# A change to a kernel

A Trainium2 kernel in raw Bass. Each change is traced through the code before it is run; then its result is given, and at the end why.

## The inputs

From the reference program:

~~~python
D_MODEL = 1024
BATCH = 1
SEQ = 1024
DEPTH = 2
DEC_BATCH = 8
DEC_SEQ = 8
PAST_LEN = 8192
PAGE_SIZE = 128
N_MIXERS = 2
N_POOL_LAYERS = (DEPTH + 1) // 2
N_GLA_LAYERS = DEPTH // 2
EXPAND = 2
D_INNER = EXPAND * D_MODEL
POOL_WINDOWS = (2, 4, 8, 16)
N_POOL_GROUPS = len(POOL_WINDOWS)
POOL_GROUP = D_INNER // N_POOL_GROUPS
POOL_BUF = max(POOL_WINDOWS) - 1
GLA_HEADS = 4
GLA_DK = D_MODEL // 2
GLA_DV = D_INNER
GLA_HK = GLA_DK // GLA_HEADS
GLA_HV = GLA_DV // GLA_HEADS
GLA_RANK = 16
GLA_GATE_NORM = 16.0
GLA_CHUNK = 32
GLA_IN = 2 * GLA_DK + 2 * GLA_DV + GLA_RANK
EPS = 1e-6
F32 = jnp.float32
kernel_name = 'hybrid_pool_gla_adaln_step'
_drawn_inputs = setup_inputs
def setup_inputs(seed: int = 0) -> dict:
    key = jax.random.key(seed)
    ks = jax.random.split(key, 20)
    nrm = lambda k, s, sc: jax.random.normal(k, s, F32) * sc
    return {
        'x_prompt': nrm(ks[0], (BATCH, SEQ, D_MODEL), 1.0),
        'x_sample': nrm(ks[1], (DEC_BATCH, DEC_SEQ, D_MODEL), 1.0),
        'c_prompt': nrm(ks[2], (BATCH, D_MODEL), 1.0),
        'c_sample': nrm(ks[3], (DEC_BATCH, D_MODEL), 1.0),
        'state_pool': nrm(ks[4], (N_POOL_LAYERS, DEC_BATCH, POOL_BUF, D_INNER), 1.0),
        'state_gla': nrm(ks[5], (N_GLA_LAYERS, DEC_BATCH, GLA_HEADS, GLA_HK, GLA_HV), 1.0),
        'ada_w': nrm(ks[6], (DEPTH, D_MODEL, 3 * D_MODEL), 0.5 * D_MODEL ** -0.5),
        'ada_b': nrm(ks[7], (DEPTH, 3 * D_MODEL), 0.02),
        'norm_g': 1.0 + nrm(ks[8], (DEPTH, D_MODEL), 0.02),
        'pool_w_in': nrm(ks[9], (N_POOL_LAYERS, D_MODEL, 2 * D_INNER), D_MODEL ** -0.5),
        'pool_w_grp': nrm(ks[10], (N_POOL_LAYERS, N_POOL_GROUPS, POOL_GROUP, POOL_GROUP), POOL_GROUP ** -0.5),
        'pool_scale': 1.0 + nrm(ks[11], (N_POOL_LAYERS, D_INNER), 0.02),
        'pool_w_out': nrm(ks[12], (N_POOL_LAYERS, D_INNER, D_MODEL), D_INNER ** -0.5),
        'gla_w_in': nrm(ks[13], (N_GLA_LAYERS, D_MODEL, GLA_IN), D_MODEL ** -0.5),
        'gla_w_gate_up': nrm(ks[14], (N_GLA_LAYERS, GLA_RANK, GLA_DK), GLA_RANK ** -0.5),
        'gla_b_gate': nrm(ks[15], (N_GLA_LAYERS, GLA_DK), 0.1),
        'gla_norm_g': 1.0 + nrm(ks[16], (N_GLA_LAYERS, GLA_DV), 0.02),
        'gla_w_out': nrm(ks[17], (N_GLA_LAYERS, GLA_DV, D_MODEL), GLA_DV ** -0.5),
        'final_g': 1.0 + nrm(ks[18], (D_MODEL,), 0.02),
    }
def setup_inputs(seed=0):
    import zlib
    import numpy as np
    out = dict(_drawn_inputs(seed))
    spreads = {}
    factors = {'pool_scale': 8.0, 'gla_norm_g': 8.0, 'final_g': 2.896}
    for name, (base, spread) in spreads.items():
        noise = np.random.default_rng([zlib.crc32(name.encode()), seed]).standard_normal(out[name].shape)
        drawn = base * np.exp(spread * noise) if base else spread * noise
        out[name] = __import__('jax').numpy.asarray(drawn.astype(out[name].dtype))
    for name, factor in factors.items():
        out[name] = (out[name] * factor).astype(out[name].dtype)
    return out
~~~

## The kernel

This version passes the check below. Parts that the changes do not touch are left out, as marked.

~~~python
import concourse.bass as bass
from concourse import mybir
from contextlib import ExitStack
P = 128
D = 1024
DI = 2048
KD = D // P
NG = 4
GW = DI // NG
KG = GW // P
TP = 1024
NB = 8
TS = 8
NS = NB * TS
T = TP + NS
BUF = 15
SEG = BUF + TS
WE = BUF + TP + NB * SEG
# ... lines 19 to 21 left out
SUP = 4 * CH
NSUP = TP // SUP
# ... lines 24 to 26 left out
NT = [(0, 364), (364, 362), (726, 362)]
# ... lines 28 to 41 left out
        self.unit, self.slot, self.names, self.after = {}, {}, [], []
        self.set, self.place, self.in_set = [], [], [0, 0]
# ... lines 44 to 53 left out
        self.units, self.slots = len(self.set), len(self.names)
def trunk(nc, x_prompt, x_sample, c_prompt, c_sample, state_pool, state_gla, ada_w, ada_b, norm_g,
# ... lines 56 to 61 left out
    PP, GP = Plan(POOL_PLAN), Plan(GLA_PLAN)
    ctx = ExitStack()
    with ctx:
        def sb(name, shape, dt=f32, stack=ctx):
            return stack.enter_context(nc.sbuf_tensor(name, shape, dt))
        ident = sb("ident", [P, P])
        ones = sb("ones", [P, P])
# ... lines 69 to 77 left out
        x_cols = sb("x_cols", [P, NSUP + 2])
        xT = sb("xT", [P, KD, T])
# ... lines 80 to 83 left out
        G = sb("G", [P, WE + 1])
        PQ = sb("PQ", [P, 2560])
        SZ = sb("SZ", [P, T])
# ... lines 87 to 103 left out
        S = sb("S", [P, GW])
        qd = sb("qd", [P, SUP])
        qs = sb("qs", [P, SUP])
        ks = sb("ks", [P, SUP])
# ... lines 108 to 126 left out
        h_hi = sb("h_hi", [P, KD, T], f32r)
        h_lo = sb("h_lo", [P, KD, T], f32r)
# ... lines 129 to 149 left out
        s1 = PQ[:, 0:WE]
# ... lines 151 to 158 left out
        ht = [PQ[:, 0:TP], PQ[:, TP:2 * TP]]
        hto = [G[:, 0:TP], oT[:].rearrange("p k t -> p (k t)")[:, 3 * D:3 * D + TP]]
        hs = PQ[:, 2 * TP:2 * TP + KD * NS].rearrange("p (k t) -> p k t", k=KD)
        sq_sum = G[:, 0:T]
        sq_part = [PQ[:, i * T:(i + 1) * T] for i in range(2)]
# ... lines 164 to 168 left out
        rstd = SZ
# ... lines 170 to 173 left out
        psA = ctx.enter_context(nc.psum_tensor("psA", [P, 3, 512], f32))
        psB = ctx.enter_context(nc.psum_tensor("psB", [P, 3, 512], f32))
        ps = [psA, psB]
        psX = ctx.enter_context(nc.psum_tensor("psX", [P, 2, 512], f32))
        X = [psX[:, i, :] for i in range(2)]
# ... lines 179 to 184 left out
        ada0_loaded = [[sem(f"ada0_loaded{i}_{half}") for half in range(2)] for i in range(6)]
# ... lines 186 to 189 left out
        x_diag, x_rows_done, x_rstd = sem("x_diag"), sem("x_rows_done"), sem("x_rstd")
        mod_done, mod_ready, gate_ready = sem("mod_done"), sem("mod_ready"), sem("gate_ready")
        mod_rows_done, mod_rows_out = sem("mod_rows_done"), sem("mod_rows_out")
        x_done, x_part, acc_done = sem("x_done"), sem("x_part"), sem("acc_done")
        sq_ready, sq_last_ready, ss_done = sem("sq_ready"), sem("sq_last_ready"), sem("ss_done")
        ht_ready, hhi_ready, h_ready, hs_ready, hshi_ready = (sem("ht_ready"), sem("hhi_ready"), sem("h_ready"),
# ... lines 196 to 202 left out
        class Stream:
            def __init__(self, tag):
# ... lines 205 to 207 left out
                self.unit_done = sem(f"{tag}_unit_done")
                self.evac = [sem(f"{tag}_evac{i}") for i in range(2)]
                self.act_ready = sem(f"{tag}_gated")
        L0, L1 = Stream("pool"), Stream("gla")
# ... lines 212 to 235 left out
        def units(plan, g, n):
# ... lines 237 to 239 left out
        def token_parts():
            return [(0, 0, 0, 364), (1, 364, 0, 362), (2, 726, 0, N2P)]
# ... lines 242 to 245 left out
        def split_slot(lay, plan, eng, g, j):
            before = plan.after[j - 2] if j >= 2 else plan.after[j - 2] - plan.units
            eng.wait_ge(lay.unit_done, units(plan, g, before))
            eng.wait_ge(lay.w_loaded[j % 2], 16 * (plan.slots // 2) * g + 16 * (j // 2 + 1))
            nc.scalar.activation(w_hi[:, j % 2, :], stage[:, j % 2, :], ACT.Copy).then_inc(lay.hi_done, 1)
        def lo_slots(lay, plan, eng, g, j):
            eng.wait_ge(lay.hi_done, g * plan.slots + j + 1)
            nc.gpsimd.tensor_tensor(w_lo[:, j % 2, :], stage[:, j % 2, :], w_hi[:, j % 2, :].bitcast(f32),
                                    ALU.subtract).then_inc(lay.lo_done, 1)
        def slot_free(lay, plan, g, j, eng):
            wait_apart(eng, lay.lo_done, g * plan.slots + j + 1)
        def root(act, src):
            nc.scalar.activation(x_cols[:, 0:NSUP], src[:, 0:NSUP], ACT.Sqrt, bias=eps[:, 0:1], scale=1.0 / D)
# ... lines 259 to 268 stand in the diff
                act.wait_ge(x_loaded[s], 16)
                if i >= 2:
                    act.wait_ge(x_squared, i - 1)
                nc.scalar.activation(w_hi[0:n, i % 2, :], xrow[s][0:n, :], ACT.Square,
                                     accum_out=x_cols[0:n, s:s + 1]).then_inc(x_squared, 1)
                if i == 3:
                    act.wait_ge(vT_done, 1)
                    nc.scalar.activation(vecT[:], X[1][:, 0:NVEC], ACT.Copy).then_inc(vec_ready, 1)
            act.wait_ge(x_squared, NSUP + 1)
            root(act, x_cols)
            rstd_out(act, 0)
        def squares_between(act):
            for m in range(KD - 1):
                act.wait_ge(x_done, m + 1)
# ... lines 283 to 288 stand in the diff
                act.wait_ge(*((x_part, t + 1) if t < 2 else (x_done, KD)))
                nc.scalar.activation(sq_part[1][:, n0:n0 + w], xT[:, KD - 1, n0:n0 + w],
                                     ACT.Square).then_inc(sq_last_ready, 1)
        def add_squares(dve, m):
            dve.wait_ge(sq_ready, m + 1)
# ... lines 294 to 328 stand in the diff
                dve.wait_ge(hhi_ready, KD * r + k + 1)
                nc.vector.scalar_tensor_tensor(
                    out=h_lo[:, k, 0:TP], in0=ht[(k // 2) % 2], scalar=mod[:, k, 0:1],
                    in1=h_hi[:, k, 0:TP].bitcast(f32), op0=ALU.add, op1=ALU.subtract).then_inc(h_ready, 1)
# ... lines 333 to 341 stand in the diff
                sh_s = mod[:, k0:k1, 1:NC_].unsqueeze(3).broadcast_to([P, k1 - k0, NB, TS])
                r_s = rstd[:, TP:T].rearrange("p (b t) -> p b t", b=NB).unsqueeze(1)\
                    .broadcast_to([P, k1 - k0, NB, TS])
                x_s = xT[:, k0:k1, TP:T].rearrange("p k (b t) -> p k b t", b=NB)
                h4 = hs[:, k0:k1, :].rearrange("p k (b t) -> p k b t", b=NB)
                done = 3 * (2 * r + n)
                nc.vector.tensor_tensor(h4, x_s, r_s, ALU.mult).then_inc(hs_ready, 1)
                dve.wait_ge(hs_ready, done + 1)
                nc.vector.tensor_tensor(h4, h4, a_s, ALU.mult).then_inc(hs_ready, 1)
                dve.wait_ge(hs_ready, done + 2)
                nc.vector.tensor_tensor(h4, h4, sh_s, ALU.add).then_inc(hs_ready, 1)
            def samples_low(n):
                k0, k1 = hs_parts[n]
                dve.wait_ge(hshi_ready, 2 * r + n + 1)
                nc.vector.tensor_tensor(h_lo[:, k0:k1, TP:T], hs[:, k0:k1, :], h_hi[:, k0:k1, TP:T].bitcast(f32),
                                        ALU.subtract).then_inc(hs_low_ready, 1)
            for k in range(0, KD, 2):
                if k in before:
# ... lines 360 to 369 stand in the diff
                pool.wait_ge(hfull_ready, 4 * r + k // 2 + 1)
                nc.gpsimd.tensor_tensor(h_lo[:, k, 0:TP], hto[(k // 2) % 2], h_hi[:, k, 0:TP].bitcast(f32),
                                        ALU.subtract).then_inc(h_odd_ready, 1)
        def h_scalar(act, r, mod, before):
            for k in range(KD):
                if k in before:
                    before[k]()
                act.wait_ge(ht_ready, KD * r + k + 1)
                src = (hto if k % 2 else ht)[(k // 2) % 2]
                nc.scalar.activation(h_hi[:, k, 0:TP], src, ACT.Identity, bias=mod[:, k, 0:1]).then_inc(hhi_ready, 1)
                if k % 2:
                    act.wait_ge(hhi_ready, KD * r + k + 1)
                    nc.scalar.activation(src, src, ACT.Identity, bias=mod[:, k, 0:1]).then_inc(hfull_ready, 1)
                if k % 4 == 1:
                    k0, k1 = hs_parts[k // 4]
                    act.wait_ge(hs_ready, 3 * (2 * r + k // 4) + 3)
                    nc.scalar.activation(h_hi[:, k0:k1, TP:T], hs[:, k0:k1, :], ACT.Copy).then_inc(hshi_ready, 1)
        def h_piece(pe, lay, plan, r, name, ks):
            u = plan.unit[name]
            if ks[0] == 0:
                set_ready(pe, lay, plan, 0, u)
# ... lines 391 to 407 stand in the diff
        def product(pe, p, u, kt, weight, act_hi, act_lo, before_k=None):
            for k in range(kt):
                if before_k:
                    before_k(k)
                last = product_step(p, u, k, kt, weight, act_hi, act_lo)
            return last
        def w8(w, k):
            return w[:, k * P:(k + 1) * P]
        def w4(half):
            return lambda w, k: w[:, k * 256 + half * P:k * 256 + half * P + P]
        def slot_ready(pe, lay, plan, g, name):
            pe.wait_ge(lay.lo_done, g * plan.slots + plan.slot[name] + 3)
        def set_ready(pe, lay, plan, g, u):
            pe.wait_ge(lay.evac[plan.set[u]], g * plan.in_set[plan.set[u]] + plan.place[u] + 1)
        def project(pe, lay, plan, g, name, within={}):
            u = plan.unit[name]
            set_ready(pe, lay, plan, g, u)
# ... lines 425 to 432 stand in the diff
                    slot_ready(pe, lay, plan, g, name)
                product(pe, plan.slot[name] % 2, plan.set[u], KG, w4(half), a_hi, a_lo,
                        before_k=lambda k: pe.wait_ge(ready, g * KG + k + 1)).then_inc(lay.unit_done, 1)
        def add_branch(dve, lay, plan, g, name, mod, chain, last_group):
            for half in range(2):
                m = int(name[1]) + half
                u = plan.unit[name] + half
                src = ps[plan.set[u]]
                dve.wait_ge(lay.unit_done, units(plan, g, u + 1))
                nc.vector.tensor_tensor(gs_tmp[:].rearrange("p (b t) -> p b t", b=NB),
                                        src[:, 2, N2P:N2P + NS].rearrange("p (b t) -> p b t", b=NB),
                                        mod[:, 16 + m, 1:NC_].unsqueeze(2).broadcast_to([P, NB, TS]),
                                        ALU.mult).then_inc(chain_v, 1)
                chain[0] += 1
                for t, n0, _, w in token_parts():
                    last = nc.vector.scalar_tensor_tensor(
                        out=xT[:, m, n0:n0 + w], in0=src[:, t, 0:w], scalar=mod[:, 16 + m, 0:1],
# ... lines 450 to 452 left out
                last.then_inc(lay.evac[plan.set[u]], 1)
                dve.wait_ge(chain_v, chain[0])
                nc.vector.tensor_tensor(xT[:, m, TP:T], xT[:, m, TP:T], gs_tmp[:], ALU.add).then_inc(chain_v, 1)
# ... lines 456 to 459 left out
        def gate_tile(dve, lay, plan, g, i, chain):
            u = plan.unit[f"Z{i}"]
            dve.wait_ge(lay.evac[plan.set[u]], evacs(plan, g, u))
            nc.vector.tensor_tensor(oT[:, i, :], oT[:, i, :], SZ[:], ALU.mult).then_inc(chain_v, 1)
# ... lines 464 to 468 left out
            nc.vector.tensor_tensor(a_lo[:, i, :], oT[:, i, :], a_hi[:, i, :].bitcast(f32),
                                    ALU.subtract).then_inc(lay.act_ready, 1)
            dve.wait_ge(lay.act_ready, g * KG + i + 1)
        def add_head(dve, g, name, chain):
            for half in range(2):
                m = int(name[1]) + half
                u = GP.unit[name] + half
                src, row = ps[GP.set[u]], scaled[half]
                dve.wait_ge(L1.unit_done, units(GP, g, u + 1))
                nc.vector.tensor_tensor(row[:, TP:T].rearrange("p (b t) -> p b t", b=NB),
                                        src[:, 2, N2P:N2P + NS].rearrange("p (b t) -> p b t", b=NB),
                                        mods[1][:, 16 + m, 1:NC_].unsqueeze(2).broadcast_to([P, NB, TS]),
                                        ALU.mult).then_inc(chain_v, 1)
# ... lines 482 to 487 left out
                nc.vector.tensor_tensor(row[:, TP:T], row[:, TP:T], rms_row[:, TP:T], ALU.mult).then_inc(chain_v, 1)
                chain[0] += 1
                dve.wait_ge(chain_v, chain[0])
                nc.vector.tensor_tensor(xT[:, m, :], xT[:, m, :], row, ALU.add).then_inc(L1.evac[GP.set[u]], 1)
                dve.wait_ge(L1.evac[GP.set[u]], evacs(GP, g, u))
        def silu_out(act, lay, plan, g, i):
            u = plan.unit[f"Z{i}"]
            act.wait_ge(lay.unit_done, units(plan, g, u + 1))
            if i:
                act.wait_ge(lay.act_ready, g * KG + i)
            for t, (n0, w) in enumerate(NT):
                last = nc.scalar.activation(SZ[:, n0:n0 + w], ps[plan.set[u]][:, t, 0:w], ACT.Silu)
            last.then_inc(lay.evac[plan.set[u]], 1)
# ... lines 501 to 509 left out
        def _(sp):
            for s in x_order:
                n = P if s < NSUP else NS
                src = x_prompt[0, s * P:(s + 1) * P, :] if s < NSUP else x_sample.rearrange("b t n -> (b t) n")
                if s == 4:
                    sp.wait_ge(vT_done, 1)
                sp.dma_start(xrow[s][0:n, :], src).then_inc(x_loaded[s], 16)
            def load_ada0(i, q):
                dst = ada0[i] if i < 4 else ada0_gate[:, i - 4, :, :]
                for half in range(2):
                    k = slice(4 * half, 4 * half + 4)
                    sp.dma_start(dst[:, k, :], ada_v[0][:, k, q * 512:(q + 1) * 512])\
                        .then_inc(ada0_loaded[i][half], 16)
            def load_first(i):
                sp.dma_start(stage[:, i, :].rearrange("p (k n) -> p k n", k=KD), w_in0[:, :, i * P:(i + 1) * P])\
                    .then_inc(L0.w_loaded[i], 16)
# ... lines 526 to 533 left out
            def pool_loads(g, first):
                def load(j):
# ... lines 536 to 538 left out
                    dst = stage[:, j % 2, :]
                    if name[0] in "UZ":
                        src = w_in0[:, :, ds(g * GW + (DI if name[0] == "Z" else 0) + i * P, P)]
                        dst = dst.rearrange("p (k n) -> p k n", k=KD)
                    else:
                        src = (w_grp if name[0] == "G" else w_out0)[:, ds(g * KG, KG), i * P:(i + 2) * P]
                        dst = dst.rearrange("p (k n) -> p k n", k=KG)
                    sp.dma_start(dst, src).then_inc(L0.w_loaded[j % 2], 16)
# ... lines 547 to 566 left out
            sp.wait_ge(mini_free, 1 + MINIS * NG)
            for i in range(2):
                sp.wait_ge(tail_stored[i], 32 + 64 * NG)
# ... lines 570 to 573 left out
            with sp.Fori(0, NG) as g:
# ... lines 575 to 583 left out
                def load(j):
                    slot_free(L1, GP, g, j, sp)
                    name = GP.names[j]
                    dst = stage[:, j % 2, :]
                    if name[0] == "O":
                        i = int(name[1])
                        src = w_out1[:, ds(g * KG, KG), i * P:(i + 2) * P]
                        dst = dst.rearrange("p (k n) -> p k n", k=KG)
                    else:
# ... lines 593 to 595 left out
                        src = w_in1[:, :, ds(col, P)]
                        dst = dst.rearrange("p (k n) -> p k n", k=KD)
                    sp.dma_start(dst, src).then_inc(L1.w_loaded[j % 2], 16)
# ... lines 599 to 622 left out
            sp.wait_ge(L1.act_ready, KG * NG)
            sp.dma_start(g_rows[:], final_g.unsqueeze(0).broadcast_to([P, D])).then_inc(g_rows_loaded, 16)
            for i in range(4):
                sp.wait_ge(s0_stored[i], 16 * (1 + 2 * NG))
            sp.wait_ge(S_stored, 16 * (1 + NG))
            for s in range(NSUP + 1):
                n = P if s < NSUP else NS
                sp.wait_ge(y_evac, s + 1)
                dst = y_prompt[0, s * P:(s + 1) * P, :] if s < NSUP else y_sample.rearrange("b t n -> (b t) n")
                sp.dma_start(dst, y_rows[0:n, s, :]).then_inc(y_stored, 16)
# ... lines 633 to 635 left out
        def _(pool):
# ... lines 637 to 647 left out
            pool.memset(ones[:], 1.0).then_inc(ident_ready, 1)
# ... lines 649 to 681 left out
            pool.sem_inc(L0.lo_done, 2)
            lo_slots(L0, PP, pool, 0, 0)
            lo_slots(L0, PP, pool, 0, 1)
            h_pool(pool, 0, 0, KD)
            for j in range(2, PP.slots):
                lo_slots(L0, PP, pool, 0, j)
            with pool.Fori(1, NG) as g:
                for j in range(PP.slots):
                    lo_slots(L0, PP, pool, g, j)
            pool.wait_ge(L0.lo_done, 2 + NG * PP.slots)
            pool.sem_inc(L1.lo_done, 2)
            pool.wait_ge(wgl_hi, 1)
# ... lines 694 to 702 stand in the diff
                    lo_slots(L1, GP, pool, g, j)
                wait_apart(pool, L1.unit_done, units(GP, g, GP.unit["V0"] + 1))
                pool.memset(Kp[:], 0.0).then_inc(kp_zero, 1)
                def scale_kp(s):
                    pool.wait_ge(kp_exp, g * NSUP + s + 1)
                    for b in range(4):
                        last = pool.tensor_tensor(Kp[:, b, 0:CH * (b + 1)], Kp[:, b, 0:CH * (b + 1)],
                                                  kT[:, s * SUP:s * SUP + CH * (b + 1)], ALU.mult)
# ... lines 711 to 737 left out
        def _(act):
            act.dma_start(c_rows[0:1, :], c_prompt).then_inc(c_loaded, 16)
            act.dma_start(c_rows[1:NC_, :], c_sample).then_inc(c_loaded, 16)
            for lo, src in ((V_ADAB, ada_b.rearrange("l (m p) -> (l m) p", p=P)),
# ... lines 742 to 746 left out
                act.dma_start(vec_rows[lo:lo + src.shape[0], :], src).then_inc(vec_loaded, 16)
            act.wait_ge(cT_done, 1)
            nc.scalar.activation(csT[:, 0:KD * NC_], X[0][:, 0:KD * NC_], ACT.Silu).then_inc(cs_ready, 1)
# ... lines 750 to 772 left out
            def pool_group(g, first):
                def u_out(i):
                    u = PP.unit[f"U{i}"]
                    act.wait_ge(L0.unit_done, units(PP, g, u + 1))
# ... lines 777 to 779 left out
                    nc.scalar.activation(seg[:, :, 0:BUF], X[0][:, 0:NB * BUF].rearrange("p (b r) -> p b r", b=NB),
                                         ACT.Copy).then_inc(hist_evac, 1)
# ... lines 782 to 787 left out
                    nc.scalar.activation(tail[:, NS:NS + BUF], ps[PP.set[u]][:, 2, N2P - BUF:N2P], ACT.Copy)\
                        .then_inc(L0.evac[PP.set[u]], 1)
                def ada_row(a, mini):
# ... lines 791 to 793 left out
                    nc.scalar.activation(mod_row[:], X[1][:, P:2 * P], ACT.Copy).then_inc(mini_free, 1)
# ... lines 795 to 798 left out
                def tail_store(i):
# ... lines 800 to 803 left out
                    nc.scalar.activation(tail_out[:, i % 2, :], X[1][0:NS + BUF, 0:P], ACT.Copy).then_inc(mini_free, 1)
# ... lines 805 to 819 left out
                for j, name in enumerate(PP.names):
                    if name[0] == "U":
                        u_out(int(name[1]))
                    if name[0] == "Z":
                        silu_out(act, L0, PP, g, int(name[1]))
                    if j + 2 < PP.slots:
                        split_slot(L0, PP, act, g, j + 2)
                    if j in extra:
                        extra[j]()
            pool_group(0, True)
            with act.Fori(1, NG) as g:
                pool_group(g, False)
            act.wait_ge(wgl_loaded, 16)
# ... lines 833 to 845 stand in the diff
            def head(g, first):
                def copy_out(name, dst, scale=1.0, wait=None):
                    u = GP.unit[name]
                    act.wait_ge(L1.unit_done, units(GP, g, u + 1))
                    if wait:
                        wait()
                    for t, (n0, w) in enumerate(NT):
                        last = nc.scalar.activation(dst[:, n0:n0 + w], ps[GP.set[u]][:, t, 0:w], ACT.Copy, scale=scale)
                    last.then_inc(L1.evac[GP.set[u]], 1)
                if not first:
                    split_slot(L1, GP, act, g, 0)
                    split_slot(L1, GP, act, g, 1)
                copy_out("Q", qT[:], scale=float(P) ** -0.5)
                split_slot(L1, GP, act, g, 2)
                copy_out("K", kT[:])
                split_slot(L1, GP, act, g, 3)
                u = GP.unit["LG"]
                act.wait_ge(L1.unit_done, units(GP, g, u + 1))
# ... lines 864 to 908 left out
                def ksT_out(s):
# ... lines 910 to 912 left out
                    nc.scalar.activation(ksT[:, s % 2, :], ps[1][:, 1, 0:P], ACT.Copy).then_inc(ksT_ready, 1)
                def o_out(s):
                    if s < NSUP:
                        act.wait_ge(o_done, g * NSUP + s + 1)
                        src, c = ps[1][:, 0, :], slice(s * SUP, (s + 1) * SUP)
                    else:
                        act.wait_ge(smp_o_done, g + 1)
                        src, c = X[0][:, 256:512], slice(TP, T)
                    if s >= 2:
                        act.wait_ge(oms_done, g * (NSUP + 1) + s - 1)
                    nc.scalar.activation(sqo[s % 2][:, 0:src.shape[1]], src, ACT.Square).then_inc(osq_ready, 1)
                    nc.scalar.activation(oT[:, :, c], src.rearrange("p (e t) -> p e t", e=KG), ACT.Copy)\
                        .then_inc(o_evac if s < NSUP else smp_o_evac, 1)
                def gate_in(i):
                    u = GP.unit[f"Z{i}"]
                    act.wait_ge(L1.unit_done, units(GP, g, u + 1))
# ... lines 929 to 933 left out
                def high(i):
                    act.wait_ge(gated, g * KG + i + 1)
                    nc.scalar.activation(a_hi[:, i, :], oT[:, i, :], ACT.Copy).then_inc(gated_hi, 1)
# ... lines 937 to 939 left out
                nc.scalar.activation(ksT_s[:], ps[1][:, 1, 0:P], ACT.Copy).then_inc(smp_ksT, 1)
# ... lines 941 to 956 left out
                nc.scalar.activation(smp_rows, X[1], ACT.Copy).then_inc(smp_rows_out, 1)
# ... lines 958 to 971 left out
                act.wait_ge(L1.unit_done, units(GP, g, u + 1))
# ... lines 973 to 992 left out
        def _(dve):
# ... lines 994 to 1002 left out
            for i, s in enumerate(x_order):
                n = P if s < NSUP else NS
                dve.wait_ge(xT_done, i + 1)
                nc.vector.tensor_copy(xT[:, :, s * P:s * P + n],
                                      ps[i % 2][:, 0:2, :].rearrange("p a (k t) -> p (a k) t", k=4)[:, :, 0:n])\
# ... lines 1008 to 1011 left out
            def mod_part(part, half, m):
                bias = vecT[:, V_ADAB + m:V_ADAB + m + 4].unsqueeze(2).broadcast_to([P, 4, NC_])
                c = half * 4 * NC_
                return nc.vector.tensor_tensor(mods[0][:, m:m + 4, :],
                                               X[0][:, c:c + 4 * NC_].rearrange("p (m c) -> p m c", c=NC_),
                                               bias, ALU.add)
            def shift_scale(part):
                dve.wait_ge(mod_done, part + 1)
                mod_part(part, 0, 4 * part)
# ... lines 1021 to 1027 stand in the diff
            mod_part(2, 1, 20).then_inc(gate_ready, 1)
            dve.wait_ge(gate_ready, 1)
            dve.wait_ge(hs_low_ready, 2)
            link(nc.vector.memset(G[:, 0:BUF], 0.0))
            chain_restart()
            dve.sem_inc(pooled, 1)
            def pool_group(g, last_group):
                chain[0] = 0
                def pool_tile(i):
                    u = PP.unit[f"U{i}"]
                    dve.wait_ge(L0.evac[PP.set[u]], evacs(PP, g, u))
                    link(nc.vector.tensor_tensor(s1[:, 1:WE], G[:, 1:WE], G[:, 0:WE - 1], ALU.add))
                    src, dst, have = s1, s2, 1
                    for k in range(3):
# ... lines 1042 to 1047 left out
                        src, dst, have = dst, src, lo
# ... lines 1049 to 1067 left out
                for m in range(KG):
                    u = PP.unit["G01"] + m
                    dve.wait_ge(L0.unit_done, units(PP, g, u + 1))
# ... lines 1071 to 1073 left out
                    last.then_inc(L0.evac[PP.set[u]], 1)
                for i in range(KG):
                    if i == 0:
                        dve.wait_ge(L0.evac[PP.set[PP.unit["G23"] + 1]], evacs(PP, g, PP.unit["G23"] + 1))
                    gate_tile(dve, L0, PP, g, i, chain)
                for name in ("O01", "O23", "O45"):
                    add_branch(dve, L0, PP, g, name, mods[0], chain, last_group)
                if last_group:
                    dve.wait_ge(mini_free, 1 + MINIS * NG)
# ... lines 1083 to 1085 left out
                        add_squares(dve, m)
                add_branch(dve, L0, PP, g, "O67", mods[0], chain, last_group)
                chain_restart()
            with dve.Fori(0, NG - 1) as g:
                pool_group(g, False)
            pool_group(NG - 1, True)
# ... lines 1092 to 1098 stand in the diff
                last = nc.vector.tensor_copy(glT[32 * t:32 * t + 2 * RANK, 0:w], gl_out[t][0:2 * RANK, 0:w])
            last.then_inc(gl_ready, 1)
            link(nc.vector.memset(G[NS:P, TP:T], 0.0))
            link(nc.vector.memset(qd_cols[:], 0.0))
            link(nc.vector.memset(att_s[:], 0.0))
            link(nc.vector.memset(att[:], 0.0))
            chain_restart()
            with dve.Fori(0, NG) as g:
# ... lines 1107 to 1110 left out
                link(nc.vector.tensor_scalar(L[:], L[:], 1.0 / 16.0, None, ALU.mult))
                for s in range(NSUP):
                    c = slice(s * SUP, (s + 1) * SUP)
                    nc.vector.tensor_tensor_scan(L[:, c], ones[:, 0:SUP], L[:, c], 0.0, ALU.mult, ALU.add)
# ... lines 1115 to 1118 left out
                def v_rows(i):
                    u = GP.unit[f"VT{i}"]
                    dve.wait_ge(L1.unit_done, units(GP, g, u + 1))
# ... lines 1122 to 1137 left out
                def scale_qk(s):
                    c = slice(s * SUP, (s + 1) * SUP)
                    dve.wait_ge(qd_exp, g * NSUP + s + 1)
                    nc.vector.tensor_tensor(qd[:], qd[:], qT[:, c], ALU.mult).then_inc(qd_ready, 1)
                    dve.wait_ge(ks_exp, g * NSUP + s + 1)
                    nc.vector.tensor_tensor(ks[:], ks[:], kT[:, c], ALU.mult).then_inc(ks_ready, 1)
                def scale_qs(s):
                    dve.wait_ge(qs_exp, g * NSUP + s + 1)
                    nc.vector.tensor_tensor(qs[:], qs[:], qT[:, s * SUP:(s + 1) * SUP], ALU.mult).then_inc(qs_ready, 1)
# ... lines 1147 to 1152 left out
                def state(s):
                    if s == 0:
                        dve.wait_ge(S_stored, g * 16 + 16)
                        dve.wait_ge(upd_done, g * NSUP + s + 1)
                        nc.vector.tensor_copy(S[:], ps[1][:, 2, :]).then_inc(S_ready, 1)
                    else:
                        dve.wait_ge(upd_done, g * NSUP + s + 1)
                        dve.wait_ge(S_ready, g * NSUP + s)
                        nc.vector.scalar_tensor_tensor(out=S[:], in0=S[:], scalar=dec[:, s:s + 1], in1=ps[1][:, 2, :],
                                                       op0=ALU.mult, op1=ALU.add).then_inc(S_ready, 1)
# ... lines 1163 to 1169 left out
                def sample_state(b):
                    dve.wait_ge(smp_upd, g * NB + b + 1)
                    nc.vector.scalar_tensor_tensor(
                        out=v[:, b, :], in0=v[:, b, :], scalar=dec[:, NSUP + b:NSUP + b + 1], in1=ps[1][:, 2, :],
                        op0=ALU.mult, op1=ALU.add).then_inc(s0_ready, 1)
                def gate_product(i):
                    u = GP.unit[f"Z{i}"]
                    dve.wait_ge(L1.evac[0], evacs(GP, g, u))
                    nc.vector.scalar_tensor_tensor(out=oT[:, i, :], in0=oT[:, i, :],
                                                   scalar=vecT[:, ds(g * KG + (V_GN + i), 1)], in1=szT[i],
                                                   op0=ALU.mult, op1=ALU.mult).then_inc(gated, 1)
                def low(i):
                    for b in range(4):
                        if i == 0:
                            dve.wait_ge(s0_stored[b], g * 32 + 32)
                    if i >= 1:
                        for b in {1: (4,), 2: (5, 6), 3: (7,)}[i]:
                            dve.wait_ge(s0_stored[b % 4], g * 32 + 48)
                    dve.wait_ge(gated_hi, g * KG + i + 1)
                    nc.vector.tensor_tensor(a_lo[:, i, :], oT[:, i, :], a_hi[:, i, :].bitcast(f32),
                                            ALU.subtract).then_inc(L1.act_ready, 1)
# ... lines 1191 to 1201 left out
                nc.vector.tensor_tensor(ks_s[:], ks_s[:], kT[:, TP:T], ALU.mult).then_inc(smp_ready, 1)
# ... lines 1203 to 1240 left out
                nc.vector.tensor_scalar(rms_diag[0:NS, TP:T], ident[0:NS, 0:NS], rms_cols[0:NS, NSUP:NSUP + 1], None,
                                        ALU.mult).then_inc(odiag_ready, 1)
# ... lines 1243 to 1256 left out
            for s in range(NSUP + 1):
# ... lines 1258 to 1261 left out
                nc.vector.scalar_tensor_tensor(out=y_rows[0:n, s, :], in0=ps_y[s % 3][0:n].rearrange("p a n -> p (a n)"),
                                               scalar=y_rms[0:n, s:s + 1], in1=g_rows[0:n, :], op0=ALU.mult,
                                               op1=ALU.mult).then_inc(y_evac, 1)
        @block.tensor
        def _(pe):
# ... lines 1267 to 1272 left out
            for i, s in enumerate(x_order):
# ... lines 1274 to 1281 left out
                if i == 2:
                    pe.wait_ge(vec_loaded, 16 * 6)
                    nc.tensor.transpose(X[1][:, 0:NVEC], vec_rows, ident[0:NVEC, 0:NVEC]).then_inc(vT_done, 1)
# ... lines 1285 to 1299 left out
            def mod_project(i):
# ... lines 1301 to 1303 left out
                src = ada0[i] if i < 4 else ada0_gate[:, i - 4]
# ... lines 1305 to 1311 left out
            pe.sem_inc(L0.unit_done, 3)
            def start_sets(lay):
                pe.sem_inc(lay.evac[0], 1)
                pe.sem_inc(lay.evac[1], 1)
            start_sets(L0)
            pe.sem_inc(L1.unit_done, 3)
# ... lines 1318 to 1332 left out
            piece("U0", (2, 3))
            piece("U1", (2, 3))
            piece("U0", (4, 5))
            mod_project(4)
            mod_project(5)
            piece("U0", (6, 7))
# ... lines 1339 to 1345 stand in the diff
                    nc.tensor.transpose(X[0][:, 0:NB * BUF], hist[:, i % 2, :], ident[0:NB * BUF, 0:NB * BUF])\
                        .then_inc(hist_T, 1)
                def ada_turn():
                    return nc.tensor.matmul(X[1][:, 2 * P:2 * P + NC_], mod_row[:], sel[:], start=True, stop=True)
                def ada_mini(a, mini):
                    wait_apart(pe, mini_free, g * MINIS + mini + 1)
# ... lines 1352 to 1354 left out
                    for k in range(KD):
                        rows = slice(CG * (k % 4), CG * (k % 4) + CG)
                        last = nc.tensor.matmul(X[1][rows, P:2 * P], csT[:, k * NC_:k * NC_ + CG], ada_stage[:, k, :], start=(k < 4),
                                                stop=(k >= 4))
                    last.then_inc(mini_done, 1)
                def tail_mini(i):
                    u = PP.unit[f"U{i}"]
                    wait_apart(pe, L0.evac[PP.set[u]], evacs(PP, g, u))
# ... lines 1363 to 1365 left out
                    nc.tensor.transpose(X[1][0:NS + BUF, 0:P], tail[:], ident[:]).then_inc(mini_done, 1)
                if first:
# ... lines 1368 to 1373 left out
                for name in PP.names[2 if first else 0:]:
                    if name[0] == "U":
                        i = int(name[1])
                        within = {6: lambda: hist_mini(i)}
                        if first:
                            within[4] = lambda: tail_mini(i - 2)
                        project(pe, L0, PP, g, name, within)
                    elif name[0] == "Z":
                        project(pe, L0, PP, g, name)
# ... lines 1383 to 1389 stand in the diff
                    if (3 if first else 1) <= j <= 4:
                        tail_mini(j - 1)
                    if 5 <= j <= 9:
                        ada_mini(j - 4, j)
                    if j == 10:
# ... lines 1395 to 1403 stand in the diff
            early("Q", (0, 1))
            early("K", (0, 1))
            early("Q", (2, 3))
            early("K", (2, 3))
            early("Q", (4, 5))
# ... lines 1409 to 1412 left out
            for t, (n0, width) in enumerate(NT):
                if t == 2:
                    pe.wait_ge(L1.evac[0], evacs(GP, 0, GP.unit["Q"]))
                for k in range(KD):
                    for pas, a in enumerate((h_hi, h_lo)):
                        last = nc.tensor.matmul(gl_out[t][0:2 * RANK, 0:width], w_gl_hl[:, k, :], a[:, k, n0:n0 + width],
# ... lines 1419 to 1421 left out
            def head(g, first):
                def v_transpose(i):
                    u = GP.unit[f"VT{i}"]
                    src = GP.unit[f"V{i}"]
                    set_ready(pe, L1, GP, g, u)
                    pe.wait_ge(L1.evac[GP.set[src]], evacs(GP, g, src))
# ... lines 1428 to 1433 left out
                    last.then_inc(L1.unit_done, 1)
                def log_decay():
# ... lines 1436 to 1442 left out
                    last.then_inc(L1.unit_done, 1)
                filled = [0]
                def fill(n):
                    for f in range(filled[0], filled[0] + n):
# ... lines 1447 to 1452 left out
                        if k == KD - 1:
                            last.then_inc(L1.unit_done, 1)
# ... lines 1455 to 1466 left out
                def key_rows(s):
# ... lines 1468 to 1472 left out
                    nc.tensor.transpose(ps[1][:, 1, 0:P], ks[:], ident[:]).then_inc(kT_done, 1)
                def output(s):
# ... lines 1475 to 1477 left out
                    for e in range(KG):
                        last = nc.tensor.matmul(ps[1][:, 0, e * P:(e + 1) * P], v[:, s, e * P:(e + 1) * P],
                                                att[:, s % 2, :], start=(e == 0), stop=(s == 0 and e == KG - 1),
                                                skip_group_check=True)
# ... lines 1482 to 1504 left out
                def sample_inter(b0):
                    for b in (b0, b0 + 1):
                        pe.wait_ge(s0_loaded[b % 4], g * 32 + (b // 4) * 16 + 16)
                        first = b < 4
# ... lines 1509 to 1523 left out
                def sample_out():
                    pe.wait_ge(smp_attr, g + 1)
                    for e in range(KG):
                        for part in (att_hi, att_lo):
                            nc.tensor.matmul(X[0][:, 256 + e * NS:256 + (e + 1) * NS], v_s[:, e * P:(e + 1) * P],
                                             part[:], start=(e == 0 and part is att_hi), stop=False,
                                             skip_group_check=True)
# ... lines 1531 to 1535 left out
                def mean_square(s):
                    n = P if s < NSUP else NS
                    pe.wait_ge(osum_ready, g * (NSUP + 1) + s + 1)
                    nc.tensor.matmul(X[0][0:n, P + s:P + s + 1], sqo[s % 2][:, 0:n], ones[:, 0:1], start=False,
                                     stop=True, skip_group_check=True).then_inc(oms_done, 1)
# ... lines 1541 to 1577 left out
                pe.sem_inc(L1.unit_done, 1)
# ... lines 1579 to 1586 left out
                last.then_inc(L1.unit_done, 1)
# ... lines 1588 to 1593 left out
                last.then_inc(L1.unit_done, 1)
# ... lines 1595 to 1630 left out
~~~

## The check

Each version is built for the chip and then run in the instruction-level simulator with its race detector on. The run must end, and the outputs must be finite and agree with the reference within bounds. A version can fail by a data race, a semaphore race, a deadlock, NaN or inf, wrong values, a read of memory that it has not written, or a refusal by the build. The simulator fills memory that was never written with NaN and refuses most reads of bytes that still belong to an earlier tile. The race detector takes semaphore waits and drains, with what follows from them, as order. Queue order serves between TensorE's matmuls and transposes, except in the row-tile case below; on another engine it does not order a compute instruction's write after an earlier compute instruction's read, whatever the distance. It also counts as data races, when nothing orders them, two engines on one PSUM bank and 32-partition quadrant, reads included; two matmuls from different row tiles of one tiling mode into one bank and quadrant; and two Pool instructions in which different Q7 cores both read or both write the same 16 partitions, the cores being counted from each operand's start partition. A wait on an engine's compute instruction covers its earlier compute instructions. Most reads of SBUF or PSUM bytes last written under another tensor's name are refused, padding included.

## Change 1, to the kernel above

~~~diff
--- before.py
+++ after.py
@@ -259,10 +259,9 @@
             nc.scalar.activation(x_cols[0:NS, NSUP:NSUP + 1], src[0:NS, NSUP:NSUP + 1], ACT.Sqrt,
                                  bias=eps[0:NS, 0:1], scale=1.0 / D).then_inc(x_std, 1)
         def rstd_out(act, r):
-            act.wait_ge(x_rows_done, r + 1)
             for t, (n0, w) in enumerate(NT):
-                last = nc.scalar.activation(rstd[:, n0:n0 + w], ps[1][:, t, 0:w], ACT.Copy)
-            last.then_inc(x_rstd, 1)
+                act.wait_ge(x_rows_done, 3 * r + t + 1)
+                nc.scalar.activation(rstd[:, n0:n0 + w], ps[1][:, t, 0:w], ACT.Copy).then_inc(x_rstd, 1)
         def squares_first(act):
             for i, s in enumerate(x_order):
                 n = P if s < NSUP else NS
@@ -283,6 +282,9 @@
                 if m >= 3:
                     act.wait_ge(acc_done, m - 2)
                 nc.scalar.activation(sq_part[m % 2] if m else sq_sum, xT[:, m, :], ACT.Square).then_inc(sq_ready, 1)
+                if m == KD - 3:
+                    act.wait_ge(L0.unit_done, 3 + NG * PP.units - 2)
+                    split_slot(L1, GP, act, 0, 0)
         def squares_last(act):
             act.wait_ge(acc_done, KD - 3)
             for t, (n0, w) in enumerate(NT):
@@ -294,35 +296,39 @@
             if m >= 2:
                 dve.wait_ge(acc_done, m - 1)
             nc.vector.tensor_tensor(sq_sum, sq_sum, sq_part[m % 2], ALU.add).then_inc(acc_done, 1)
-        def norm_sums(pe):
-            for i, src in enumerate((sq_sum, sq_part[0], sq_part[1])):
-                if i == 0:
-                    pe.wait_ge(acc_done, KD - 3)
-                if i == 1:
-                    pe.wait_ge(sq_ready, KD - 1)
-                for s in range(NSUP + 1):
-                    n = P if s < NSUP else NS
-                    if i == 2:
-                        pe.wait_ge(sq_last_ready, 1 if s < 2 else 2 if s < 5 else 3)
-                    last = nc.tensor.matmul(X[0][0:n, s:s + 1], src[:, s * P:s * P + n], ones[:, 0:1],
-                                            start=(i == 0 and s == 0), stop=(i == 2), skip_group_check=True)
-            last.then_inc(ss_done, 1)
+        def norm_sum(pe, i):
+            src = (sq_sum, sq_part[0], sq_part[1])[i]
+            if i == 0:
+                pe.wait_ge(acc_done, KD - 3)
+            if i == 1:
+                pe.wait_ge(sq_ready, KD - 1)
+            for s in range(NSUP + 1):
+                n = P if s < NSUP else NS
+                if i == 2:
+                    pe.wait_ge(sq_last_ready, 1 if s < 2 else 2 if s < 5 else 3)
+                last = nc.tensor.matmul(X[0][0:n, s:s + 1], src[:, s * P:s * P + n], ones[:, 0:1],
+                                        start=(i == 0 and s == 0), stop=(i == 2), skip_group_check=True)
+            if i == 2:
+                last.then_inc(ss_done, 1)
+        diag_parts = ((0, 3), (3, 6), (6, NSUP))
         def rstd_diag(dve, r, diag):
             dve.wait_ge(x_std, r + 1)
             nc.vector.reciprocal(x_cols[:, 0:NSUP], x_cols[:, 0:NSUP])
             nc.vector.reciprocal(x_cols[0:NS, NSUP:NSUP + 1], x_cols[0:NS, NSUP:NSUP + 1]).then_inc(x_inverse, 1)
             nc.vector.memset(diag[NS:P, TP:T], 0.0)
             dve.wait_ge(x_inverse, r + 1)
-            nc.vector.tensor_tensor(diag[:, 0:TP].rearrange("p (s t) -> p s t", s=NSUP),
-                                    ident[:].unsqueeze(1).broadcast_to([P, NSUP, P]),
-                                    x_cols[:, 0:NSUP].unsqueeze(2).broadcast_to([P, NSUP, P]), ALU.mult)
+            for s0, s1 in diag_parts:
+                nc.vector.tensor_tensor(diag[:, s0 * P:s1 * P].rearrange("p (s t) -> p s t", s=s1 - s0),
+                                        ident[:].unsqueeze(1).broadcast_to([P, s1 - s0, P]),
+                                        x_cols[:, s0:s1].unsqueeze(2).broadcast_to([P, s1 - s0, P]),
+                                        ALU.mult).then_inc(x_diag, 1)
             nc.vector.tensor_scalar(diag[0:NS, TP:T], ident[0:NS, 0:NS], x_cols[0:NS, NSUP:NSUP + 1], None,
                                     ALU.mult).then_inc(x_diag, 1)
         def rstd_rows(pe, r, diag):
-            pe.wait_ge(x_diag, r + 1)
             for t, (n0, w) in enumerate(NT):
-                last = nc.tensor.matmul(ps[1][:, t, 0:w], ones[:], diag[:, n0:n0 + w], start=True, stop=True)
-            last.then_inc(x_rows_done, 1)
+                pe.wait_ge(x_diag, 4 * r + (1, 2, 4)[t])
+                nc.tensor.matmul(ps[1][:, t, 0:w], ones[:], diag[:, n0:n0 + w], start=True, stop=True)\
+                    .then_inc(x_rows_done, 1)
         hs_parts = ((0, 4), (4, 8))
         def h_vector(dve, r, mod, before):
             def low(k):
@@ -333,9 +339,17 @@
             def scaled_x(k):
                 if k >= 4:
                     dve.wait_ge(h_odd_ready if k % 2 else h_ready, 4 * r + k // 2 - 1)
-                nc.vector.scalar_tensor_tensor(
-                    out=(hto if k % 2 else ht)[(k // 2) % 2], in0=xT[:, k, 0:TP],
-                    scalar=mod[:, 8 + k, 0:1], in1=rstd[:, 0:TP], op0=ALU.mult, op1=ALU.mult).then_inc(ht_ready, 1)
+                dst = (hto if k % 2 else ht)[(k // 2) % 2]
+                if k == 0:
+                    for t, n0, _, w in token_parts():
+                        dve.wait_ge(x_rstd, 3 * r + t + 1)
+                        last = nc.vector.scalar_tensor_tensor(
+                            out=dst[:, n0:n0 + w], in0=xT[:, k, n0:n0 + w], scalar=mod[:, 8 + k, 0:1],
+                            in1=rstd[:, n0:n0 + w], op0=ALU.mult, op1=ALU.mult)
+                    last.then_inc(ht_ready, 1)
+                else:
+                    nc.vector.scalar_tensor_tensor(out=dst, in0=xT[:, k, 0:TP], scalar=mod[:, 8 + k, 0:1],
+                                                   in1=rstd[:, 0:TP], op0=ALU.mult, op1=ALU.mult).then_inc(ht_ready, 1)
             def samples(n):
                 k0, k1 = hs_parts[n]
                 a_s = mod[:, 8 + k0:8 + k1, 1:NC_].unsqueeze(3).broadcast_to([P, k1 - k0, NB, TS])
@@ -360,10 +374,9 @@
                     before[k]()
                 scaled_x(k)
                 scaled_x(k + 1)
+                low(k)
                 if k % 4 == 0:
                     samples(k // 4)
-                low(k)
-                if k % 4 == 0:
                     samples_low(k // 4)
         def h_pool(pool, r, k0, k1):
             for k in range(k0 + 1, k1, 2):
@@ -391,17 +404,20 @@
                 slot_ready(pe, lay, plan, 0, name)
             for k in ks:
                 pe.wait_ge(h_odd_ready if k % 2 else h_ready, 4 * r + k // 2 + 1)
+                last = product_step(plan.slot[name] % 2, plan.set[u], k, KD, w8, h_hi, h_lo, (0, 1))
+            for k in ks:
                 pe.wait_ge(hs_low_ready, 2 * r + k // 4 + 1)
-                last = product_step(plan.slot[name] % 2, plan.set[u], k, KD, w8, h_hi, h_lo)
+                last = product_step(plan.slot[name] % 2, plan.set[u], k, KD, w8, h_hi, h_lo, (2,))
             if ks[-1] == KD - 1:
                 last.then_inc(lay.unit_done, 1)
         def mod_finish(dve, r, mod, k0, k1):
             g_b = vecT[:, V_NG + 8 * r + k0:V_NG + 8 * r + k1].unsqueeze(2).broadcast_to([P, k1 - k0, NC_])
             nc.vector.scalar_tensor_tensor(out=mod[:, 8 + k0:8 + k1, :], in0=mod[:, 8 + k0:8 + k1, :], scalar=1.0,
                                            in1=g_b, op0=ALU.add, op1=ALU.mult).then_inc(mod_ready, 1)
-        def product_step(p, u, k, kt, weight, act_hi, act_lo):
+        def product_step(p, u, k, kt, weight, act_hi, act_lo, parts=(0, 1, 2)):
             for pas, (w, a) in enumerate(((w_hi, act_hi), (w_hi, act_lo), (w_lo, act_hi))):
-                for t, (n0, width) in enumerate(NT):
+                for t in parts:
+                    n0, width = NT[t]
                     last = nc.tensor.matmul(ps[u][:, t, 0:width], weight(w[:, p, :], k), a[:, k, n0:n0 + width],
                                             start=(k == 0 and pas == 0), stop=(k == kt - 1 and pas == 2))
             return last
@@ -425,8 +441,10 @@
             slot_ready(pe, lay, plan, g, name)
             product(pe, plan.slot[name] % 2, plan.set[u], KD, w8, h_hi, h_lo,
                     before_k=lambda k: k in within and within[k]()).then_inc(lay.unit_done, 1)
-        def project_inner(pe, lay, plan, g, name, ready):
+        def project_inner(pe, lay, plan, g, name, ready, between=None):
             for half in range(2):
+                if half and between:
+                    between()
                 u = plan.unit[name] + half
                 set_ready(pe, lay, plan, g, u)
                 if half == 0:
@@ -694,9 +712,8 @@
             pool.tensor_tensor(w_gl_hl[:, :, RANK:2 * RANK], w_gl[:], w_gl_hl[:, :, 0:RANK].bitcast(f32),
                                ALU.subtract).then_inc(wgl_lo, 1)
             lo_slots(L1, GP, pool, 0, 0)
-            h_pool(pool, 1, 0, 2)
             lo_slots(L1, GP, pool, 0, 1)
-            h_pool(pool, 1, 2, KD)
+            h_pool(pool, 1, 0, KD)
             pool.sem_clear(chain_p)
             def head(g, first):
                 for j in range(2 if first else 0, GP.slot["Z1"] + 1):
@@ -833,13 +850,11 @@
             nc.scalar.activation(w_gl_hl[:, :, 0:RANK], w_gl[:], ACT.Copy).then_inc(wgl_hi, 1)
             nc.scalar.activation(x_cols[:, NSUP + 1:NSUP + 2], eps[:], ACT.Sqrt)
             squares_between(act)
-            act.wait_ge(L0.unit_done, 3 + NG * PP.units - 2)
-            split_slot(L1, GP, act, 0, 0)
             squares_last(act)
+            act.wait_ge(L0.unit_done, 3 + NG * PP.units)
+            split_slot(L1, GP, act, 0, 1)
             act.wait_ge(ss_done, 1)
             root(act, X[0])
-            act.wait_ge(L0.unit_done, 3 + NG * PP.units)
-            split_slot(L1, GP, act, 0, 1)
             rstd_out(act, 1)
             act.wait_ge(mod_ready, 3)
             h_scalar(act, 1, mods[1], {})
@@ -1021,7 +1036,6 @@
                 link(mod_part(part, 1, 8 + 4 * part))
                 mod_finish(dve, 0, mods[0], 4 * part, 4 * part + 4)
                 dve.wait_ge(mod_ready, part + 1)
-            dve.wait_ge(x_rstd, 1)
             h_vector(dve, 0, mods[0], {0: lambda: shift_scale(0), 4: lambda: shift_scale(1)})
             dve.wait_ge(mod_done, 3)
             mod_part(2, 0, 16)
@@ -1092,7 +1106,6 @@
             rstd_diag(dve, 1, sum_diag)
             link(nc.vector.memset(gs_tmp[:], 0.0))
             dve.sem_inc(lg_ready, 1)
-            dve.wait_ge(x_rstd, 2)
             h_vector(dve, 1, mods[1], {})
             for t, (n0, w) in enumerate(NT):
                 dve.wait_ge(gl_done, t + 1)
@@ -1339,7 +1352,7 @@
             piece("U1", (4, 5))
             mod_turn(4)
             mod_turn(5).then_inc(mod_done, 1)
-            def pool_products(g, first):
+            def pool_products(g, first, final=False):
                 def hist_mini(i):
                     pe.wait_ge(hist_evac, g * KG + i + 1)
                     pe.wait_ge(hist_loaded[i % 2], g * 32 + (i // 2) * 16 + 16)
@@ -1383,7 +1396,8 @@
                     elif name[0] == "G":
                         project_inner(pe, L0, PP, g, name, diff_ready)
                     else:
-                        project_inner(pe, L0, PP, g, name, L0.act_ready)
+                        project_inner(pe, L0, PP, g, name, L0.act_ready,
+                                      (lambda: norm_sum(pe, 0)) if final and name == "O67" else None)
                     j = PP.slot[name]
                     if j == 0:
                         ada_mini(0, 0)
@@ -1395,9 +1409,11 @@
                         wait_apart(pe, mini_free, g * MINIS + MINIS)
                         ada_turn().then_inc(mini_done, 1)
             pool_products(0, True)
-            with pe.Fori(1, NG) as g:
+            with pe.Fori(1, NG - 1) as g:
                 pool_products(g, False)
-            norm_sums(pe)
+            pool_products(NG - 1, False, True)
+            norm_sum(pe, 1)
+            norm_sum(pe, 2)
             rstd_rows(pe, 1, sum_diag)
             def early(name, ks):
                 h_piece(pe, L1, GP, 1, name, ks)
~~~

### Trace

1. Hunks in order.
- `rstd_out`: wait and increment per bank `t` (`x_rows_done`, `x_rstd`, psB to SZ).
- `squares_between`: `split_slot(L1, GP, act, 0, 0)` moves inside, after m = 5.
- `norm_sums` becomes `norm_sum(pe, i)`, on X[0].
- `rstd_diag`: three parts plus the sample part, so four `x_diag` increments. `rstd_rows` waits per bank.
- `scaled_x`: k = 0 is split into three token parts.
- `h_vector`: `low(k)` goes before `samples`.
- `h_piece`/`product_step`: banks 0 and 1 first, then bank 2.
- `project_inner`: a `between` callback.
- Pool: `lo_slots(L1, GP, pool, 0, 1)` goes before all of `h_pool`.
- ACT: `split_slot(..., 0, 1)` goes before the `ss_done` wait.
- DVE: both `x_rstd` waits are removed.
- PE: `Fori(1, NG - 1)`, then a static last group with `norm_sum(pe, 0)` inside.

2. `rstd_rows` waits `4 * r + (1, 2, 4)[t]`. Bank 0 reads diag columns 0 to 364, and part (0,3) covers 0 to 384. Bank 1 reads up to 726, and parts 1 and 2 cover up to 768. Bank 2 reads 726 to 1088 and waits for all four, with the earlier memset covered by the same DVE count. For r = 1 the values are 5, 6 and 8, and the total is 8. All increments come from DVE in order, so the columns agree.

3. `rstd_out` waits `3 * r + t + 1`: 1, 2, 3, then 4, 5, 6. PE increments once per bank. ACT reads bank t of psB while PE may write bank t+1; the Trainium skill's PSUM page counts collisions by bank and quadrant, so separate banks are clean. Before r = 1, psB is last read by DVE in `add_branch`, ahead of `rstd_diag` on that engine, so the `x_diag` wait covers it.

4. Do the removed `x_rstd` waits leave a read unordered? `scaled_x(0)` waits `3 * r + t + 1` for each t, and with t = 2 it needs 3r+3. All later reads of `rstd`, samples included, follow that wait on DVE. `token_parts` gives widths 364, 362 and N2P = 298, ending at 1024.

At r = 0, `shift_scale(0)` now runs before any `x_rstd` wait and reads `vecT`. ACT writes `vecT` in `squares_first` before `root`, and `rstd_diag` waits on `x_std` from `root`, so that wait covers the ACT copy. X[0] is guarded by `mod_done`. The suspicion closes.

5. Can the early write to `ht[0]` = `PQ[:, 0:TP]` hit a diag that PE still reads? Placement of the diags is left out. If the diag starts at PQ column 0, part t writes only columns whose bank has already been read. If it is `sq_part[1]`, it starts at 1088, beyond `ht[0]`. If it lies in G, `scaled_x(1)` writes it after all three counts. The partial sums in PQ are read before `ss_done`, hence before the diag. Nothing printed leaves this open.

6. `low(0)` before `samples(0)`: ACT at k = 0 raises `hhi_ready` to KD*r+1, which satisfies `low(0)`. ACT at k = 1 needs only `ht_ready` KD*r+2, already raised by `scaled_x(1)`, then waits `hs_ready`, which DVE reaches after `low(0)`. At k = 4, `low(4)` needs `hhi_ready` 5, which ACT gives before its next `hs_ready` wait at k = 5. No cycle.

Does the memset of `G[:, 0:BUF]` still follow Pool's read of `hto[0]` at k = 5? DVE waits `mod_done` 3. PE raises it after `piece("U1", (4, 5))`, which waits for `h_odd_ready` 3. That line closes it.

7. `h_piece`: banks 0 and 1 cover tokens 0 to 726, entirely below TP, so `h_ready`/`h_odd_ready` suffice. Bank 2 waits `hs_low_ready`. The start flag falls at k = 0, pass 0 for each bank, and each bank is its own zero region. For ks = (0,1), bank 2 runs after both k of banks 0 and 1; the last piece's `last` is the final bank-2 matmul. `unit_done` then covers the earlier ones, PE matmuls completing in order.

8. The last group: `norm_sum(pe, 0)` runs between the halves of O67 and waits `acc_done` 5. DVE's `add_squares` call stands before `add_branch` for O67; the loop head is left out, but nothing between `pool_group(NG - 1, True)` and `rstd_diag` can hold more, so m = 1..5 comes there. It needs `sq_ready` 6, the square of m = 5, which needs `x_done` 6 from O45. On ACT that square precedes the new split. `mini_free` follows from minis and turns at slots up to 10, before O67. PE's wait is met without O67's second half.

9. The static call `pool_products(NG - 1, False, True)` covers g = 3 after the loop covers 1 and 2, keeping every counter. `final` reaches only O67.

Is X[0] free? Its last earlier use is hist, transposed by PE and evacuated by ACT before the squares; `acc_done` implies `sq_ready`, so it follows that evacuation. Start at s = 0 clears the bank on all quadrants, and other columns overwrite and then accumulate. The second half of O67 writes psA/psB, so the open sums in X[0] keep their bits.

10. The moved split of L1 slot 0 writes `w_hi[0]`. The wait `3 + NG * PP.units - 2` means every unit except O67's two is done. With 4 U, 4 Z, 2 G and 4 O names, O67 has slot 13 and uses index 1; O45, at index 0, is done. `L1.w_loaded[0]` needs SP, which needs `L1.lo_done` 2; Pool adds that after `L0.lo_done` reaches its end. That depends on O67's split, issued earlier by ACT, not on its matmuls. The square for m = 6 is only delayed, and neither PE's `norm_sum(0)` nor DVE's adds need it.

11. The split of slot 1 keeps its `L0.unit_done` wait for all units, so `w_hi[1]` is free; `w_lo[1]` follows through `hi_done`. PE's second O67 half does not need ACT's `root`. SP's load 1 needs only `lo_done` 2, already added. Pool's `lo_slots(..., 0, 1)` waits `hi_done` 2, which ACT gives before `rstd_out`, while `h_pool` needs `hfull_ready`, given after it. The order on Pool matches the order on ACT.

12. Names: `s1` inside `rstd_diag` is local to that function and does not disturb `s1 = PQ[:, 0:WE]`. `token_parts` and `product_step` are defined before any call. Operands are of the old kinds: broadcasts sliced to three or two tiles, all in SBUF on partitions 0 to 127.

13. No fault is found on the printed lines. The riskiest new access is the early split into `w_hi[0]` together with the mid-O67 sums. The wait `3 + NG * PP.units - 2` closes the first, and `acc_done` KD-3 closes the second. The remaining doubt is the hidden placement of the diag buffers. The forecast is that the version passes.

Verdict before the run: it passes the check (chance of passing: 87 in 100).

### Result

The version passed the check. It also gave the right result on a Trainium2 chip.

## Why change 1 passed

A near version failed with a data race:

~~~text
PsumBankConflict: PSUM bank conflict (core 0): Activation READ(psB) and the earlier DVE READ(psB) both use PSUM bank 3, partitions 0-31, and nothing orders them: the earlier instruction is DVE instruction #478 and engine Activation is only synchronized with DVE instructions through #476.
[cut]
~~~

From that version to this one:

~~~diff
--- before.py
+++ after.py
@@ -260,8 +260,7 @@
                                  bias=eps[0:NS, 0:1], scale=1.0 / D).then_inc(x_std, 1)
         def rstd_out(act, r):
-            act.wait_ge(x_rows_done, r + 1)
             for t, (n0, w) in enumerate(NT):
-                last = nc.scalar.activation(rstd[:, n0:n0 + w], ps[1][:, t, 0:w], ACT.Copy)
-            last.then_inc(x_rstd, 1)
+                act.wait_ge(x_rows_done, 3 * r + t + 1)
+                nc.scalar.activation(rstd[:, n0:n0 + w], ps[1][:, t, 0:w], ACT.Copy).then_inc(x_rstd, 1)
         def squares_first(act):
             for i, s in enumerate(x_order):
@@ -329,6 +328,6 @@
             for t, (n0, w) in enumerate(NT):
                 pe.wait_ge(x_diag, 4 * r + (1, 2, 4)[t])
-                last = nc.tensor.matmul(ps[1][:, t, 0:w], ones[:], diag[:, n0:n0 + w], start=True, stop=True)
-            last.then_inc(x_rows_done, 1)
+                nc.tensor.matmul(ps[1][:, t, 0:w], ones[:], diag[:, n0:n0 + w], start=True, stop=True)\
+                    .then_inc(x_rows_done, 1)
         hs_parts = ((0, 4), (4, 8))
         def h_vector(dve, r, mod, before):
@@ -343,11 +342,10 @@
                 dst = (hto if k % 2 else ht)[(k // 2) % 2]
                 if k == 0:
-                    dve.wait_ge(x_rows_done, r + 1)
                     for t, n0, _, w in token_parts():
+                        dve.wait_ge(x_rstd, 3 * r + t + 1)
                         last = nc.vector.scalar_tensor_tensor(
                             out=dst[:, n0:n0 + w], in0=xT[:, k, n0:n0 + w], scalar=mod[:, 8 + k, 0:1],
-                            in1=ps[1][:, t, 0:w], op0=ALU.mult, op1=ALU.mult)
+                            in1=rstd[:, n0:n0 + w], op0=ALU.mult, op1=ALU.mult)
                     last.then_inc(ht_ready, 1)
-                    dve.wait_ge(x_rstd, r + 1)
                 else:
                     nc.vector.scalar_tensor_tensor(out=dst, in0=xT[:, k, 0:TP], scalar=mod[:, 8 + k, 0:1],
~~~

The easiest place to break is bank-by-bank use of psB. PE fills `ps[1][:, t, 0:w]`, and while it fills the next bank another engine already reads the earlier one. In this version only ACT reads those row sums: `rstd_out` waits `3 * r + t + 1` on `x_rows_done` and copies bank t into `rstd`. DVE's `scaled_x(0)` waits the same count on `x_rstd` and reads `rstd` in SBUF, so psB has one reader per bank and DVE starts only after ACT's copy of that part.

The near version let DVE read `in1=ps[1][:, t, 0:w]` after `dve.wait_ge(x_rows_done, r + 1)`. At r = 1 ACT's copies waited on that same PE count, so both engines were released by PE and neither waited for the other before reading. DVE's `dve.wait_ge(x_rstd, r + 1)` came only after its reads. The message names exactly this: Activation READ(psB) against the earlier DVE READ(psB), bank 3, partitions 0-31. The deciding rule, two engines on one PSUM bank and quadrant with reads included, is in the check's text and in the Trainium skill's PSUM page. `in1=rstd[:, n0:n0 + w]` behind the per-part `x_rstd` wait removes the DVE read.

The trace in hindsight. Steps 3 and 4 decided it: the per-bank `x_rows_done` count orders ACT after PE, and `scaled_x(0)` waits for 3r+1 to 3r+3. For the row sums themselves step 3 weighed ACT against PE only; the ACT against DVE pair at r = 0 and 1 closes because `scaled_x` reads `rstd`, as step 4 traced.

Step 10 holds in its conclusion: the plan list is left out, but the 14 names that the code uses, with O67 last, give O67 slot 13 and index 1 and O45 slot 12 and index 0. Only its count for the first load is off: `slot_free` waits for `j + 1`, so load 0 needs `L1.lo_done` 1, not 2, and the same `pool.sem_inc(L1.lo_done, 2)` meets it. Step 5 rested on left-out lines for the diag buffers; the pass settles that doubt for the simulator, and the chip run gave the right result.

To carry over. When a change lets a consumer start per PSUM bank, check for each bank that every pair of engines reading it is ordered by a wait, or a chain of waits, from one reader to the other, since a shared wait on the producer does not order two readers.
